# A change to a kernel

A Trainium2 kernel in Tile for eight cores. Each change is traced through the code before it is run; then its result is given, and at the end why.

## The inputs

From the reference program:

~~~python
D_MODEL = 2048
BATCH = 1
SEQ = 256
DEPTH = 1
HEAD_DIM = 128
N_HEADS_DSA = 8
N_HEADS_MOBA = 8
KV_LATENT = 256
IDX_HEADS = 16
IDX_DIM = 64
DSA_TOPK_MAX = 256
MOBA_BLOCK = 256
MOBA_TOPK_MAX = 3
N_MEM = 256
N_HEADS_MEM = 4
D_FF = -(-8 * D_MODEL // (3 * 256)) * 256
ATTN_Q_BLOCK = 128
MOBA_Q_BLOCK = 64
DSA_WIDTH = N_HEADS_DSA * HEAD_DIM
MOBA_WIDTH = N_HEADS_MOBA * HEAD_DIM
MEM_WIDTH = N_HEADS_MEM * HEAD_DIM
SPLIT_SIZES = (DSA_WIDTH, KV_LATENT, IDX_HEADS * IDX_DIM, IDX_DIM, IDX_HEADS,
               MOBA_WIDTH, MOBA_WIDTH, MOBA_WIDTH, D_MODEL, D_MODEL)
IN_WIDTH = sum(SPLIT_SIZES)
ALPHA = (2.0 * DEPTH) ** 0.25
BETA = (8.0 * DEPTH) ** -0.25
LN_EPS = 1e-5
kernel_name = 'hybrid_dsa_moba_gated_deepnorm'
_drawn_inputs = setup_float32
def setup_float32(seed: int = 0) -> dict:
    key = jax.random.key(0)
    ks = jax.random.split(key, 20)
    f32 = jnp.float32
    def nrm(k, shape, scale):
        return jax.random.normal(k, shape, f32) * scale
    v_off = sum(SPLIT_SIZES[:7])
    col_scale = jnp.ones((IN_WIDTH,), f32).at[v_off:v_off + MOBA_WIDTH].set(BETA)
    kv_scale = jnp.ones((2 * MEM_WIDTH,), f32).at[MEM_WIDTH:].set(BETA)
    return {
        'x': nrm(ks[0], (BATCH, SEQ, D_MODEL), 1.0),
        'mem': nrm(ks[1], (BATCH, N_MEM, D_MODEL), 1.0),
        'w_in': nrm(ks[2], (DEPTH, D_MODEL, IN_WIDTH), D_MODEL ** -0.5) * col_scale,
        'b_gate': nrm(ks[3], (DEPTH, 2, D_MODEL), 0.02),
        'kv_norm_g': 1.0 + nrm(ks[4], (DEPTH, KV_LATENT), 0.02),
        'idx_k_norm_g': 1.0 + nrm(ks[5], (DEPTH, IDX_DIM), 0.02),
        'idx_k_norm_b': nrm(ks[6], (DEPTH, IDX_DIM), 0.02),
        'w_uk': nrm(ks[7], (DEPTH, N_HEADS_DSA, HEAD_DIM, KV_LATENT), HEAD_DIM ** -0.5),
        'w_uv': nrm(ks[8], (DEPTH, N_HEADS_DSA, KV_LATENT, HEAD_DIM), BETA * KV_LATENT ** -0.5),
        'w_o_dsa': nrm(ks[9], (DEPTH, DSA_WIDTH, D_MODEL), BETA * DSA_WIDTH ** -0.5),
        'w_o_moba': nrm(ks[10], (DEPTH, MOBA_WIDTH, D_MODEL), BETA * MOBA_WIDTH ** -0.5),
        'w_out': nrm(ks[11], (DEPTH, D_MODEL, D_MODEL), BETA * D_MODEL ** -0.5),
        'w_q_mem': nrm(ks[12], (DEPTH, D_MODEL, MEM_WIDTH), D_MODEL ** -0.5),
        'w_kv_mem': nrm(ks[13], (DEPTH, D_MODEL, 2 * MEM_WIDTH), D_MODEL ** -0.5) * kv_scale,
        'w_o_mem': nrm(ks[14], (DEPTH, MEM_WIDTH, D_MODEL), BETA * MEM_WIDTH ** -0.5),
        'w_ffn_in': nrm(ks[15], (DEPTH, D_MODEL, 2 * D_FF), BETA * D_MODEL ** -0.5),
        'w_ffn_out': nrm(ks[16], (DEPTH, D_FF, D_MODEL), BETA * D_FF ** -0.5),
        'ln_g': 1.0 + nrm(ks[17], (DEPTH, 3, D_MODEL), 0.02),
        'ln_b': nrm(ks[18], (DEPTH, 3, D_MODEL), 0.02),
    }
def setup_float32(seed=0):
    import zlib
    import numpy as np
    out = dict(_drawn_inputs(seed))
    spreads = {}
    factors = {'b_gate': 8.0, 'kv_norm_g': 8.0, 'idx_k_norm_g': 8.0, 'idx_k_norm_b': 8.0}
    for name, (base, spread) in spreads.items():
        noise = np.random.default_rng([zlib.crc32(name.encode()), seed]).standard_normal(out[name].shape)
        drawn = base * np.exp(spread * noise) if base else spread * noise
        out[name] = __import__('jax').numpy.asarray(drawn.astype(out[name].dtype))
    for name, factor in factors.items():
        out[name] = (out[name] * factor).astype(out[name].dtype)
    return out
def setup_inputs():
    return {k: jnp.asarray(v).astype(jnp.bfloat16) for k, v in setup_float32(0).items()}
~~~

## The kernel

This version passes the check below. Parts that the changes do not touch are left out, as marked.

~~~python
import contextlib
import numpy as np
import ml_dtypes
from concourse import mybir
import concourse.bass as bass
BF = mybir.dt.bfloat16
F32 = mybir.dt.float32
ALU = mybir.AluOpType
ACT = mybir.ActivationFunctionType
AX = mybir.AxisListType
G8 = [list(range(8))]
ALPHA = 2.0 ** 0.25
EPS = 1e-5
NEG = -1e30
TAKEN = -3e38
SCALE = 128.0 ** -0.5
def input_shard_spec():
    return {}
def _consts():
# ... lines 20 to 27 left out
    p = np.arange(128)
    for i in range(8):
        selq[i, p % 8 == i] = 1.0
    perm = np.zeros((128, 128), np.float32)
    perm[p, 8 * (p % 16) + p // 16] = 1.0
    cb = np.concatenate([eye, np.ones((128, 32), np.float32), dm[0], dm[1], selq, perm], 1)
    selr = np.zeros((128, 8, 128), np.float32)
    for c in range(8):
        for q in range(16):
            selr[q::16, c, 8 * q + c] = 1.0
# ... lines 38 to 44 stand in the diff
    pc[:, :, 5] = -0.5
    causal = np.zeros((8, 32, 256), np.float32)
    for c in range(8):
        j = c % 4
        pc[c, :, 0] = 2.0 ** -(2 * j + 1)
        pc[c, :, 1] = 2.0 ** -(2 * j + 2)
        pc[c, :, 2] = 1.0 if c >= 4 else 0.0
        pc[c, :, 3] = 0.0 if c >= 4 else 1.0
        for i in range(32):
            tt = 128 * (i // 16) + 16 * c + i % 16
            causal[c, i, tt + 1:] = NEG
    return (cb.astype(ml_dtypes.bfloat16), selr.reshape(128, 1024).astype(ml_dtypes.bfloat16),
            cf, pc, causal)
def kernel(tc, ins, outs):
    nc = tc.nc
    V, A, P, S, T = nc.vector, nc.scalar, nc.gpsimd, nc.sync, nc.tensor
    pid = nc.partition_id()
    isd = pid // 4
    half = pid % 2
    cb_np, selr_np, cf_np, pc_np, ca_np = _consts()
    t_cb = nc.inline_tensor(cb_np, name="t_cb")
    t_selr = nc.inline_tensor(selr_np, name="t_selr")
    t_cf = nc.inline_tensor(cf_np, name="t_cf")
    t_pc = nc.inline_tensor(pc_np, name="t_pc")
    t_ca = nc.inline_tensor(ca_np, name="t_ca")
    x = ins["x"][0]
    w_in = ins["w_in"][0].rearrange("(k p) c -> p k c", p=128)
    kview = lambda ap: ap.rearrange("(k p) c -> p k c", p=128)
    own2 = lambda ap: ap.rearrange("(r k p) c -> r p k c", p=128, k=2)[bass.ds(pid, 1)].rearrange("a p k c -> (a p) k c")
    def load(eng, out, in_, after=None):
        d = eng.dma_start(out, in_)
        for a in ([] if after is None else after if isinstance(after, list) else [after]):
            tc.add_manual_dep(d.ins, a.ins.name,
                              mybir.DependencyInfo(mybir.DependencyClass.Sync, mybir.DependencyReason.DATA),
                              reason="order of loads and exchanges")
        return d
    with contextlib.ExitStack() as stack:
        sb = stack.enter_context(tc.sbuf_pool(name="sb", bufs=1))
        wk = stack.enter_context(tc.sbuf_pool(name="wk", bufs=2))
# ... lines 84 to 87 left out
        def ps(name, dt=F32):
            return pp.tile([128, 512 if dt == F32 else 1024], dt, tag="ps", name=name)
        def rsqrt(out, in_, scale):
            n = out.shape[0]
            A.activation(out, in_, ACT.Ln, bias=eps[0:n], scale=scale)
            return A.activation(out, out, ACT.Exp, scale=-0.5)
        def exchange(name, o, i, **kw):
            with tc.collective(replica_groups=G8, shared_outs=[o], sems=1, stream=name) as cc:
                inc = cc.remote_dma_broadcast_einops(o, i, remote_sem=cc.sems[0], **kw)
                cc.wait_inc(cc.sems[0], inc, acquire=[o])
        stack.enter_context(tc.manual_schedule(engines={mybir.EngineType.PE, mybir.EngineType.DVE, mybir.EngineType.SP, mybir.EngineType.Activation}))
        wz = sb.tile([128, 512], BF, name="wz")
        V.memset(wz[:], 0.0)
        wps = pwarm.tile([128, 512], F32, name="wps")
        def warm(n):
            for _ in range(n):
                T.matmul(wps[:], wz[:, 0:128], wz[:], start=True, stop=True)
        A.preload_act_table_set("natural_log_exp_and_others")
        onef = sb.tile([8, 128], F32, name="onef")
        V.memset(onef[:], 1.0 / 2048)
# ... lines 108 to 111 left out
        wb = [ea.tile([128, 16, 256], BF, name=f"wb{i}") for i in range(3)]
        wga = ea.tile([128, 16, 512], BF, name="wga")
        idt = sb.tile([128, 160], BF, name="idt")
        A.dma_start(idt[:], t_cb[:, 0:160])
# ... lines 116 to 118 left out
            (A if i % 2 else S).dma_start(xn[:, :, 512 * i:512 * i + 512], xv[:, :, 512 * i:512 * i + 512])
        pc = sb.tile([128, 6], F32, name="pc")
        eps = pc[:, 4:5]
        A.dma_start(pc[:], t_pc[bass.ds(pid, 1)].rearrange("a p c -> (a p) c"))
        prk = ea.tile([2, 128], BF, name="prk")
        for j in range(2):
            A.dma_start(prk[0:1, 64 * j:64 * j + 64], ins["idx_k_norm_g"][:, :])
        jj = pid % 4
        off1 = S.snap(jj * 256 + 3408 - isd * 2128)
        off2 = S.snap(jj * 256 + 2384 - isd * 2384)
# ... lines 129 to 140 stand in the diff
        P.dma_start(prm[0:32, :], ins["ln_g"][0, 0:2].rearrange("a (r c) -> (a r) c", c=128))
        P.dma_start(prm[32:64, :], ins["ln_b"][0, 0:2].rearrange("a (r c) -> (a r) c", c=128))
        P.dma_start(prm[64:96, :], ins["b_gate"][0].rearrange("a (r c) -> (a r) c", c=128))
        P.dma_start(prm[96:98, :], ins["kv_norm_g"][0].rearrange("(r c) -> r c", c=128))
        ca = ea.tile([32, 256], F32, name="ca")
        P.dma_start(ca[:], t_ca[bass.ds(pid, 1)].rearrange("a p c -> (a p) c"))
        idb = idt[:, 0:128]
        oneb = idt[:, 128:129]
        idf = cfa[:, 0:32]
        selhw = cfa[:, 32:64]
        warm(6)
        xT = ea.tile([128, 16, 256], BF, name="xT")
        for g in range(4):
            px = ps(f"px{g}", BF)
            for kk in range(4):
                for t in range(2):
                    T.transpose(px[:, 256 * kk + 128 * t:256 * kk + 128 * t + 128],
                                xn[:, t, 512 * g + 128 * kk:512 * g + 128 * kk + 128], idb)
            for hf, cp in ((0, V.tensor_copy), (1, A.copy)):
# ... lines 160 to 162 left out
        for k in range(16):
            for c in range(2):
                T.matmul(pb1[c][:, 0:256], wb[0][:, k, 128 * c:128 * c + 128], xT[:, k, :], start=k == 0, stop=k == 15)
        xoT = ea.tile([128, 16, 32], BF, name="xoT")
        V.tensor_copy(xoT[:].rearrange("p k (b q) -> p k b q", b=2),
                      xT[:].rearrange("p k (b s q) -> p k b s q", b=2, s=8)[:, :, :, bass.ds(pid, 1), :].rearrange("p k b s q -> p k b (s q)"))
        qcp = []
        for c in range(2):
            for ho in range(2):
# ... lines 172 to 174 left out
                qcp.append((V.tensor_copy if c == 0 else A.copy)(dst, src))
        qr = sb.tile([128, 8, 128], F32, name="qr", tag="qr")
        exchange("qx", qr[:], qs[:].rearrange("p s a c t -> p s (a c t)"), rearrange="R p S f -> S p R f")
        qT = ea.tile([128, 2, 256], BF, name="qT")
        pb2 = [ps(f"pb2{c}") for c in range(2)]
        def block2(c, k0, k1):
            for k in range(k0, k1):
                T.matmul(pb2[c][:, 0:256], wb[1][:, k, 128 * c:128 * c + 128], xT[:, k, :], start=k == 0, stop=k == 15)
            if k1 == 16:
                A.mul(qT[:, c, :], pb2[c][:, 0:256], SCALE)
        pt = ps("pt", BF)
# ... lines 186 to 193 stand in the diff
        st6 = ea.tile([32, 6], F32, name="st6")
        mv = ea.tile([32, 2], F32, name="mv")
        rs = ea.tile([32, 1], F32, name="rs")
        V.bn_stats(st6[:], pkw[0:32, 0:64])
        V.bn_aggr(mv[:], st6[:])
        rsqrt(rs[:], mv[:, 1:2], 1.0)
        kn2 = ea.tile([32, 2, 64], F32, name="kn2")
# ... lines 201 to 207 stand in the diff
        kcp = V.tensor_scalar(ksnd[:], pkT[:, 0:32], kgc[:, 0:1], kgc[:, 1:2], ALU.mult, ALU.add)
        kall = sb.tile([128, 256], F32, name="kall")
        exchange("kx", kall[:], ksnd[:], repeat="R p (b q) -> S p (b R q)", sizes=dict(b=2))
        pcol = sb.tile([128, 98], F32, name="pcol")
        V.tensor_copy(pcol[:], pt[:, 0:98])
        wsc = ea.tile([128, 4], F32, name="wsc")
        for ho in range(2):
            for hh in range(2):
                b0 = 64 * ho + 32 * hh
# ... lines 217 to 224 stand in the diff
        S.dma_start(wuk[:], ins["w_uk"][0, bass.ds(hoff, 2)].rearrange("h p c -> p h c"))
        wuv = ea.tile([128, 2, 2, 128], BF, name="wuv")
        for h in range(2):
            S.dma_start(wuv[:, :, h, :], ins["w_uv"][0, bass.ds(hoff + h, 1)].rearrange("a (k p) d -> p (a k) d", p=128))
        cb = ea.tile([128, 512], BF, name="cb")
        S.dma_start(cb[:], t_cb[:, 160:672])
        dm = [cb[:, 0:256], cb[:, 256:512]]
        c256 = S.snap(pid * 256)
        for g in range(2):
# ... lines 234 to 239 stand in the diff
        hb = sb.tile([128, 4], F32, name="hb")
        V.tensor_scalar(hb[:], own[:, 8:12], -1.0, None, ALU.mult)
        own_gb1 = sb.tile([128, 2, 2], BF, name="own_gb1")
        V.tensor_copy(own_gb1[:, :, 0], own[:, 0:2])
        V.tensor_copy(own_gb1[:, :, 1], own[:, 4:6])
        ab = sb.tile([128, 8], F32, name="ab")
        V.tensor_scalar(ab[:, 4:6], own[:, 0:2], ALPHA, None, ALU.mult)
        V.tensor_scalar(ab[:, 6:8], own[:, 4:6], ALPHA, None, ALU.mult)
        V.tensor_tensor(ab[:, 0:2], ab[:, 4:6], own[:, 2:4], ALU.mult)
        V.tensor_tensor(ab[:, 2:4], ab[:, 6:8], own[:, 2:4], ALU.mult)
        sI = sb.tile([128, 3, 128], BF, name="sI")
# ... lines 251 to 257 stand in the diff
            T.matmul(p_[:, 0:256], qr[:, 4 + j, :], kall[:], start=True, stop=True)
            rl = wk.tile([128, 256], F32, name="rl", tag="wa")
            A.activation(rl[:], p_[:, 0:256], ACT.Relu)
            if j == 0:
# ... lines 262 to 272 stand in the diff
            m8 = wk.tile([32, 8], F32, name="m8")
            V.max(m8[:], sc[:])
            V.match_replace(sc[:], m8[:], sc[:], TAKEN)
        msn = ea.tile([32, 256], BF, name="msn")
        mlast = V.tensor_scalar(msn[:], sc[:], -2e38, NEG, ALU.is_gt, ALU.mult)
        msk = sb.tile([128, 2, 256], BF, name="msk")
        exchange("mx", msk[:], msn[:], repeat="R (b p) f -> S (R p) b f", sizes=dict(b=2))
        wo = [sb.tile([128, 8, 256], BF, name=f"wo{i}") for i in range(2)]
        load(S, wo[0][:], kview(ins["w_o_moba"][0])[:, :, bass.ds(c256, 256)], after=mlast)
        S.dma_start(wo[1][:], kview(ins["w_o_dsa"][0])[:, :, bass.ds(c256, 256)])
        wout = sb.tile([128, 16, 256], BF, name="wout")
        for h in range(2):
            S.dma_start(wout[:, 8 * h:8 * h + 8, :], kview(ins["w_out"][0])[:, 8 * h:8 * h + 8, bass.ds(c256, 256)])
        w1b = sb.tile([128, 16, 896], BF, name="w1b")
        wf = kview(ins["w_ffn_in"][0])
        wfo = ins["w_ffn_out"][0]
        f0 = S.snap(pid * 704)
        def load_w1b(u, h, after=None):
            k = slice(4 * h, 4 * h + 4)
            load(S, w1b[:, k, 448 * u:448 * u + 448], wf[:, k, bass.ds(f0 + 5632 * u + 256, 448)], after=after)
# ... lines 293 to 297 left out
        for t in range(2):
            p_ = ps(f"pb3{t}")
            for k in range(16):
                T.matmul(p_[:, 0:256], xT[:, k, 128 * t:128 * t + 128], wb[2][:, k, :], start=k == 0, stop=k == 15)
            junk = wk.tile([128, 256], F32, name="junk", tag="wa")
            A.activation(junk[:], p_[:, 0:256], ACT.Square, accum_out=ssq[:, t:t + 1])
            rsqrt(rsc[:, t:t + 1], ssq[:, t:t + 1], 1.0 / 256)
            A.mul(rsc[:, t:t + 1], rsc[:, t:t + 1], pc[:, 2:3])
            A.mul(cn[:, t, :], p_[:, 0:256], rsc[:, t:t + 1])
            A.mul(vm[:, t, :], p_[:, 0:256], pc[:, 3:4])
        gt = sb.tile([128, 2, 2, 256], F32, name="gt")
        pgt = {}
        def gate(g, c, k0, k1):
            if k0 == 0:
                pgt[g, c] = ps(f"pgt{g}{c}")
            p_ = pgt[g, c]
            for k in range(k0, k1):
                T.matmul(p_[:, 0:256], wga[:, k, 256 * g + 128 * c:256 * g + 128 * c + 128], xT[:, k, :], start=k == 0, stop=k == 15)
            if k1 == 16:
                A.activation(gt[:, g, c, :], p_[:, 0:256], ACT.Exp, bias=hb[:, 2 * g + c:2 * g + c + 1], scale=-1.0)
        pw = ps("pw", BF)
        for h in range(2):
            for c in range(2):
                T.transpose(pw[:, 256 * h + 128 * c:256 * h + 128 * c + 128], wuk[:, h, 128 * c:128 * c + 128], idb)
        wukT = ea.tile([128, 2, 2, 128], BF, name="wukT")
        A.copy(wukT[:].rearrange("p h c d -> p (h c d)"), pw[:, 0:512])
        gate(0, 0, 0, 10)
        pcT = ps("pcT", BF)
        for t in range(2):
            for c in range(2):
                T.transpose(pcT[:, 256 * c + 128 * t:256 * c + 128 * t + 128], cn[:, t, 128 * c:128 * c + 128], idb)
        for c in range(2):
            A.mul(cnT[:, c, :], pcT[:, 256 * c:256 * c + 256], pcol[:, 96 + c:97 + c])
# ... lines 331 to 333 left out
        for h in range(2):
            p_ = ps(f"pk{h}")
            for c in range(2):
                T.matmul(p_[:, 0:256], wukT[:, h, c, :], cnT[:, c, :], start=c == 0, stop=False)
            T.matmul(p_[:, 0:256], idb, kTm[:, h, :], start=False, stop=True)
            A.copy(kT[:, h, :], p_[:, 0:256])
# ... lines 340 to 358 left out
        def soft_max(h):
            for t in range(2):
# ... lines 361 to 363 left out
                V.tensor_reduce(nm[:, i:i + 1], d, AX.X, ALU.max, negate=True)
                A.activation(pr[h][:, 128 * t:128 * t + n], d, ACT.Exp, bias=nm[:, i:i + 1], accum_out=sm[:, i:i + 1])
        def soft_n(h, t):
            i = 2 * h + t
            d = pr[h][:, 128 * t:128 * t + 128 * (t + 1)]
            V.reciprocal(sm[:, i:i + 1], sm[:, i:i + 1])
            V.tensor_scalar(d, d, sm[:, i:i + 1], None, ALU.mult)
        def soft_t(h):
            pT = ps(f"pT{h}", BF)
            for i in range(3):
                T.transpose(pT[:, 128 * i:128 * i + 128], pr[h][:, 128 * i:128 * i + 128], idb)
            V.tensor_copy(prT[h][:], pT[:, 0:384])
        def att(h):
# ... lines 377 to 379 left out
            o = A.copy(oT[:, h, :], o_[:, 0:256])
            exchange(f"ox{h}", oa[h][:], oT[:, h, :], repeat="R p f -> S p R f")
            return o
        def gate_fin(g):
            V.tensor_scalar(gt[:, g], gt[:, g], 1e38, 1.0, ALU.min, ALU.add)
            A.activation(gt[:, g], gt[:, g], ACT.Ln)
            A.activation(gt[:, g], gt[:, g], ACT.Exp, scale=-1.0)
        ksd = sb.tile([128, 8, 512], BF, name="ksd", tag="snd")
        krv = sb.tile([128, 8, 512], BF, name="krv", tag="rcv")
        ksv = ksd[:].rearrange("p (h j) f -> p h j f", j=2)
        kvl = [None]
        def mem_k(h):
            p_ = ps(f"pmk{h}")
            for c in range(2):
                T.matmul(p_[:, 0:256], wkv[:, c, 128 * h:128 * h + 128], mT[:, c, :], start=c == 0, stop=c == 1)
            A.copy(ksv[:, h, 0, 0:256], p_[:, 0:256])
            P.tensor_copy(ksv[:, h, 1, 0:256], ksv[:, h, 0, 0:256])
        def mem_v(t):
            p_ = ps(f"pmv{t}")
            for c in range(2):
                T.matmul(p_[:], mT[:, c, 128 * t:128 * t + 128], wkv[:, c, 512:1024], start=c == 0, stop=c == 1)
            for j, cp in ((0, A.copy), (1, V.tensor_copy)):
                kvl[0] = cp(ksv[:, :, j, 256 + 128 * t:384 + 128 * t], p_[:].rearrange("p (h d) -> p h d", h=4))
        soft_max(0)
        soft_max(1)
        for t in range(2):
            p_ = ps(f"pv{t}")
            for c in range(2):
                T.matmul(p_[:, 0:256], cnT[:, c, 128 * t:128 * t + 128], wuv[:, c, :, :].rearrange("p h d -> p (h d)"), start=c == 0, stop=False)
            T.matmul(p_[:, 0:256], idb, vm[:, t, :], start=False, stop=True)
            A.copy(vv[:, t, :], p_[:, 0:256])
        gate(0, 1, 4, 14)
        soft_n(0, 0)
        soft_n(0, 1)
        soft_t(0)
        gate(0, 1, 14, 16)
        gate(1, 0, 0, 6)
        soft_n(1, 0)
        soft_n(1, 1)
        att(0)
# ... lines 420 to 429 stand in the diff
        xw = sb.tile([128, 2, 256], F32, name="xw")
        P.tensor_scalar(xw[:], xT[:, bass.ds(pid * 2, 2), :], ALPHA, None, ALU.mult)
        xwg = sb.tile([128, 2, 256], F32, name="xwg")
        for c in range(2):
            P.tensor_scalar(xwg[:, c, :], xw[:, c, :], own[:, c:c + 1], None, ALU.mult)
        early.close()
        la = stack.enter_context(tc.sbuf_pool(name="la", bufs=1, reuse_waits="tile"))
        w2 = la.tile([128, 6, 2048], BF, name="w2")
        w1a = la.tile([128, 16, 512], BF, name="w1a")
# ... lines 439 to 445 stand in the diff
        for h in range(2):
            if h == 1:
                pm = ps("pm", BF)
                for c in range(2):
                    for t in range(2):
                        T.transpose(pm[:, 256 * c + 128 * t:256 * c + 128 * t + 128], mo[:, t, 128 * c:128 * c + 128], idb)
                mT = sb.tile([128, 2, 256], BF, name="mT")
                A.copy(mT[:].rearrange("p c t -> p (c t)"), pm[:, 0:512])
            for c in range(2):
# ... lines 455 to 457 left out
        for c in range(2):
            t1 = wk.tile([128, 256], F32, name="mt1", tag="wa")
            t2 = wk.tile([128, 256], F32, name="mt2", tag="wb")
            V.tensor_tensor(t1[:], pab[c][0][:, 0:256], gt[:, 1, c, :], ALU.mult)
            V.tensor_tensor(t2[:], pab[c][1][:, 0:256], gt[:, 0, c, :], ALU.mult)
            mgl = V.tensor_tensor(mg[:, c, :], t1[:], t2[:], ALU.add)
            exchange(f"mg{c}", ma[c][:], mg[:, c, :], repeat="R p f -> S p R f")
        wq = sb.tile([128, 2, 512], BF, name="wq")
        load(S, wq[:], own2(ins["w_q_mem"][0]), after=mgl)
        for h in range(4):
            mem_k(h)
        for t in range(2):
            mem_v(t)
# ... lines 471 to 477 stand in the diff
        for j in range(2):
            V.tensor_copy(z1g[:, :, j, 128:130], own_gb1[:])
        py = [ps(f"py{c}") for c in range(2)]
        for hf in range(2):
            for c in range(2):
                for r in range(8):
# ... lines 484 to 495 stand in the diff
                T.matmul(p2[:], onef[:], sa[:], start=True, stop=True)
            else:
                for i in range(2):
                    T.matmul(p2[:], oneh[:], sa[:, i, :], start=i == 0, stop=i == 1)
            return p2
        def stat_full(name, p2):
            mu = sb.tile([128, 256], F32, name="mu" + name)
            rst = sb.tile([128, 256], F32, name="rst" + name)
            muc = A.mul(mu[:], p2[:, 0:256], -1.0)
            A.square(rst[:], p2[:, 0:256])
            V.tensor_tensor(rst[:], p2[:, 256:512], rst[:], ALU.subtract)
            rsqrt(rst[:], rst[:], 1.0)
            return mu, rst, muc
        qlast = [None, None]
        qsd = la.tile([128, 8, 130], BF, name="qsd")
        pq = [ps(f"pq{h}") for h in range(4)]
        psta = ps("psta")
        for c in range(2):
            jt = lambda a: a.rearrange("p (j t) -> p j t", j=2)
            V.tensor_tensor(z1[:, c, :], xw[:, c, :], py[c][:, 0:256], ALU.add)
            V.scalar_tensor_tensor(z1g[:, c, :, 0:128], jt(py[c][:, 0:256]), own[:, c:c + 1], jt(xwg[:, c, :]), ALU.mult, ALU.add)
            A.copy(zb[:, c, 0, :], z1[:, c, :])
            A.square(zb[:, c, 1, :], z1[:, c, :])
# ... lines 519 to 559 stand in the diff
        smm = sb.tile([128, 1], F32, name="smm_")
# ... lines 561 to 585 stand in the diff
            T.matmul(om_[:, 0:128], kvm[:, 256 + 128 * i:384 + 128 * i], pmT[:, 128 * i:128 * i + 128], start=i == 0, stop=i == 1)
        om = sb.tile([128, 128], BF, name="om_s")
# ... lines 588 to 594 stand in the diff
        za = [sb.tile([128, 8, 258], BF, name=f"za{c}", tag=f"big{c}") for c in range(2)]
        for c in range(2):
            P.tensor_copy(za[c][:, :, 256:258].rearrange("p r g -> p g r"),
                          pcol[:, 0:64].rearrange("p (g l r c) -> p l c g r", g=2, l=2, c=2)[:, 1, c])
        warm(5)
        pwm = [ps(f"pwm{c}") for c in range(2)]
        for c in range(2):
            for h in range(4):
                T.matmul(pwm[c][:, 0:256], wom[:, h, 128 * c:128 * c + 128], oma[:, 2 * h:2 * h + 2, :].rearrange("p j t -> p (j t)"), start=h == 0, stop=h == 3)
        pstb = ps("pstb")
        for c in range(2):
            V.scalar_tensor_tensor(z2g[:, c, :], pwm[c][:, 0:256], own[:, 2 + c:3 + c], x1g[:, c, :], ALU.mult, ALU.add)
# ... lines 607 to 644 stand in the diff
        def fev(p_):
            bw = wk.tile([128, 2], F32, name="bw")
            A.copy(bw[:], p_[:, 256:258])
            t1 = wk.tile([128, 256], F32, name="ft1", tag="wa")
            V.scalar_tensor_tensor(t1[:], mu2[:], bw[:, 0:1], p_[:, 0:256], ALU.mult, ALU.add)
            V.tensor_tensor(t1[:], t1[:], rst2[:], ALU.mult)
            return t1, bw
        def wcol(m, u):
            if m < 2:
                return lambda k: w1a[:, k, 256 * u + 128 * m:256 * u + 128 * m + 128]
            return lambda k: w1b[:, k, 448 * u + 128 * (m - 2):448 * u + 128 * (m - 2) + 128]
        def fout(m, pg_, pu_):
            tg, bg = fev(pg_)
            sg = wk.tile([128, 256], F32, name="sg", tag="wb")
            A.activation(sg[:], tg[:], ACT.Silu, bias=bg[:, 1:2])
# ... lines 660 to 666 stand in the diff
        mu2, rst2, _ = stat_full("b", stat_bcast("b", sa2))
        fout(0, pg0, pu0)
        def ftile(m):
            pp2 = []
            for u in range(2):
                p_ = ps(f"pf{'gu'[u]}{m}")
                for hf in range(2):
                    fmm(p_, wcol(m, u), hf)
                pp2.append(p_)
            fout(m, *pp2)
        ftile(1)
        x2t = la.tile([128, 2, 256], F32, name="x2t", tag="x1")
        x2s = la.tile([128, 2, 256], BF, name="x2s")
        for c in range(2):
            P.tensor_tensor(x2t[:, c, :], z2[:, c, :], mu2[:], ALU.add)
            P.tensor_tensor(x2t[:, c, :], x2t[:, c, :], rst2[:], ALU.mult)
            P.tensor_scalar(x2t[:, c, :], x2t[:, c, :], own[:, 2 + c:3 + c], own[:, 6 + c:7 + c], ALU.mult, ALU.add)
            P.tensor_scalar(x2s[:, c, :], x2t[:, c, :], ALPHA, None, ALU.mult)
# ... lines 685 to 689 left out
        for b in range(2):
            for c in range(2):
                T.transpose(px2[:, 256 * b + 128 * c:256 * b + 128 * c + 128], x2s[:, c, 128 * b:128 * b + 128], idb)
        x2k = la.tile([128, 512], BF, name="x2k")
        A.copy(x2k[:], px2[:, 0:512])
        x2r = sb.tile([128, 512], BF, name="x2r")
        exchange("x2", x2r[:], x2k[:], rearrange="R (S q) f -> S (R q) f")
# ... lines 697 to 700 left out
        sg = wk.tile([128, 256], F32, name="sgt", tag="wb")
        A.activation(sg[64:128, :], tt[0:64, :], ACT.Silu, bias=bt[0:64, 1:2])
        V.scalar_tensor_tensor(hT[64:128, 5, :], tt[64:128, :], bt[64:128, 1:2], sg[64:128, :], ALU.add, ALU.mult)
        g3 = la.tile([128, 2, 256], BF, name="g3")
        p_ = ps("pg3")
        T.matmul(p_[:], cq[:], g3r[:].rearrange("p a f -> p (a f)"), start=True, stop=True)
        A.copy(g3[:].rearrange("p a f -> p (a f)"), p_[:])
# ... lines 708 to 714 left out
        z3 = [None, None]
        fsl = [None]
        def fo_mm(b, e0, e1, last_apart=False, hook=None):
            pf = {e: ps(f"pf{b}{e}") for e in range(e0, e1)}
            for part in ((0, 5), (5, 6)) if last_apart else ((0, 6),):
                for e in range(e0, e1):
                    for i in range(*part):
                        if hook is not None and i == 3:
                            hook()
                        T.matmul(pf[e][:, 0:256], hT[:, korder[i], 128 * b:128 * b + 128], w2[:, korder[i], 256 * e:256 * e + 256], start=i == 0, stop=i == 5)
            for e in range(e0, e1):
                fsl[0] = (A.copy if e % 2 == 0 else V.tensor_copy)(fs[:, b, 256 * e:256 * e + 256], pf[e][:, 0:256])
        def fo_x(b, e0, e1):
            f = slice(256 * e0, 256 * e1)
            exchange(f"fx{b}{e0}", frt[:, b, f], fs[:, b, f], rearrange="R (S q) f -> S (R q) f")
        def z_mm(b, e0, e1):
            if z3[b] is None:
                z3[b] = ps(f"z3{b}")
                T.matmul(z3[b][:, 0:256], perm[:], x2r[:, 256 * b:256 * b + 256], start=True, stop=False)
            for e in range(e0, e1):
# ... lines 735 to 752 stand in the diff
            V.scalar_tensor_tensor(yb[:], y3[:], r3[:, 0:1], g3[:, 1, :], ALU.mult, ALU.add)
            return yb
        def store(b, yb):
            with tc.collective(replica_groups=G8, shared_outs=[yo[b][:]], sems=2, stream=f"yx{b}") as cc:
                for i in range(2):
                    r = slice(64 * i, 64 * i + 64)
                    cc.remote_dma_broadcast_einops(yo[b][r], yb[r], remote_sem=cc.sems[i], repeat="R p f -> S p R f")
                for i in range(2):
                    cc.wait_inc(cc.sems[i], 16, acquire=[yo[b][64 * i:64 * i + 64]])
# ... lines 762 to 782 left out
        for o, i in pend:
            load(S, o, i, after=fsl[0])
# ... lines 785 to 788 left out
~~~

## The check

Each version is built for the chip and then run in the instruction-level simulator with its race detector on. The run must end, and the outputs must be finite and agree with the reference within bounds. A version can fail by a data race, a semaphore race, a deadlock, NaN or inf, wrong values, a read of memory that it has not written, or a refusal by the build. The simulator fills memory that was never written with NaN and refuses most reads of bytes that still belong to an earlier tile. Tile gives a tile its slot at its first write; tiles of one tag take their slots in the order in which the code first writes them, while other ready work may be reordered; a deadlock over slots is found when the kernel is built. The race detector takes semaphore waits and drains, with what follows from them, as order. Queue order serves between TensorE's matmuls and transposes, except in the row-tile case below; on another engine it does not order a compute instruction's write after an earlier compute instruction's read, whatever the distance. It also counts as data races, when nothing orders them, two engines on one PSUM bank and 32-partition quadrant, reads included; two matmuls from different row tiles of one tiling mode into one bank and quadrant; and two Pool instructions in which different Q7 cores both read or both write the same 16 partitions, the cores being counted from each operand's start partition. A wait on an engine's compute instruction covers its earlier compute instructions. Most reads of SBUF or PSUM bytes last written under another tensor's name are refused, padding included.

## Change 1, to the kernel above

~~~diff
--- before.py
+++ after.py
@@ -38,7 +38,7 @@
     selhw = (np.arange(128)[:, None] % 32 == np.arange(32)[None, :]).astype(np.float32)
     comb = np.zeros((128, 128), np.float32)
     for i in range(128):
-        comb[i, p // 8 == i // 8] = 1.0 / 2048
+        comb[i, p // 8 == i // 8] = 1.0 / 8
     cf = np.concatenate([eye[:, 0:32], selhw, comb], 1)
     pc = np.zeros((8, 128, 6), np.float32)
     pc[:, :, 4] = EPS
@@ -129,12 +129,11 @@
         off3 = S.snap(jj * (1 - isd) * 256 + 4432 - isd * 3408)
         for h in range(4):
             S.dma_start(wb[0][:, 4 * h:4 * h + 4, :], w_in[:, 4 * h:4 * h + 4, bass.ds(off1, 256)])
-        for j in range(2):
-            S.dma_start(prk[1:2, 64 * j:64 * j + 64], ins["idx_k_norm_b"][:, :])
-        S.dma_start(wb[1][:, 0:4, :], w_in[:, 0:4, bass.ds(off2, 256)])
         kw = ea.tile([128, 16, 80], BF, name="kw")
         S.dma_start(kw[:], w_in[:, :, 2304:2384])
-        S.dma_start(wb[1][:, 4:8, :], w_in[:, 4:8, bass.ds(off2, 256)])
+        S.dma_start(wb[1][:, 0:8, :], w_in[:, 0:8, bass.ds(off2, 256)])
+        for j in range(2):
+            P.dma_start(prk[1:2, 64 * j:64 * j + 64], ins["idx_k_norm_b"][:, :])
         cfa = sb.tile([128, 64], F32, name="cfa")
         P.dma_start(cfa[:], t_cf[:, 0:64])
         prm = ea.tile([98, 128], BF, name="prm")
@@ -186,8 +185,6 @@
         T.transpose(pt[:, 98:100], prk[:], idb[0:2, 0:2])
         kgc = ea.tile([128, 2], F32, name="kgc")
         V.tensor_copy(kgc[:], pt[:, 98:100])
-        block2(0, 0, 4)
-        block2(1, 0, 4)
         pkw = ps("pkw")
         for k in range(16):
             T.matmul(pkw[0:32, 0:80], xoT[:, k, :], kw[:, k, :], start=k == 0, stop=k == 15)
@@ -201,7 +198,7 @@
         for i in range(2):
             V.tensor_scalar(kn2[:, i, :], pkw[0:32, 0:64], mv[:, 0:1], rs[:, 0:1], ALU.subtract, ALU.mult)
         pkT = ps("pkT")
-        block2(0, 4, 6)
+        block2(0, 0, 6)
         T.transpose(pkT[:, 0:32], kn2[:].rearrange("p a d -> p (a d)"), idf[0:32, :])
         T.transpose(pt[:, 0:98], prm[:], idb[0:98, 0:98])
         ksnd = ea.tile([128, 32], F32, name="ksnd")
@@ -217,8 +214,8 @@
                 V.tensor_copy(wsc[b0:b0 + 32, :], pkw[0:32, 64:80].rearrange("p (j h) -> p h j", j=4)[:, 2 * hh + ho, :])
         for c in range(2):
             A.mul(kTm[:, c, :], pb1[c][:, 0:256], pc[:, 3:4])
-        load(S, wb[1][:, 8:16, :], w_in[:, 8:16, bass.ds(off2, 256)], after=kcp)
-        load(S, wb[2][:, 0:8, :], w_in[:, 0:8, bass.ds(off3, 256)])
+        load(S, wb[1][:, 8:16, :], w_in[:, 8:16, bass.ds(off2, 256)], after=qcp)
+        load(S, wb[2][:, 0:8, :], w_in[:, 0:8, bass.ds(off3, 256)], after=kcp)
         S.dma_start(wb[2][:, 8:16, :], w_in[:, 8:16, bass.ds(off3, 256)])
         hoff = S.snap(jj * 2)
         wuk = ea.tile([128, 2, 256], BF, name="wuk")
@@ -234,6 +231,10 @@
             for h in range(2):
                 S.dma_start(wga[:, 8 * h:8 * h + 8, 256 * g:256 * g + 256],
                             w_in[:, 8 * h:8 * h + 8, bass.ds(c256 + 5456 + 2048 * g, 256)])
+        mo = sb.tile([128, 2, 256], BF, name="mo")
+        load(S, mo[:], ins["mem"][0].rearrange("(t p) c -> p t c", p=128)[:, :, bass.ds(c256, 256)])
+        wkv = sb.tile([128, 2, 1024], BF, name="wkv")
+        S.dma_start(wkv[:], own2(ins["w_kv_mem"][0]))
         own = sb.tile([128, 12], F32, name="own")
         V.tensor_copy(own[:].rearrange("p (a c) -> p a c", c=2),
                       pcol[:, 0:96].rearrange("p (a r c) -> p a r c", a=6, c=2)[:, :, bass.ds(pid, 1), :].rearrange("p a r c -> p a (r c)"))
@@ -251,7 +252,7 @@
         for i in range(3):
             P.tensor_scalar(sI[:, i, :], idb, pc[:, i:i + 1], None, ALU.mult)
         block2(0, 6, 8)
-        block2(1, 4, 8)
+        block2(1, 0, 8)
         acc = ea.tile([128, 256], F32, name="acc")
         for j in range(4):
             p_ = ps(f"plg{j}")
@@ -262,11 +263,11 @@
                 V.tensor_scalar(acc[:], rl[:], wsc[:, 0:1], None, ALU.mult)
             else:
                 V.scalar_tensor_tensor(acc[:], rl[:], wsc[:, j:j + 1], acc[:], ALU.mult, ALU.add)
-        block2(0, 8, 12)
+        block2(0, 8, 16)
+        block2(1, 8, 10)
         psc = ps("psc")
         T.matmul(psc[0:32, 0:256], selhw, acc[:], start=True, stop=True)
-        block2(0, 12, 16)
-        block2(1, 8, 16)
+        block2(1, 10, 16)
         sc = ea.tile([32, 256], F32, name="sc")
         V.tensor_tensor(sc[:], psc[0:32, 0:256], ca[:], ALU.add)
         for r in range(8):
@@ -420,10 +421,6 @@
         soft_t(1)
         gate(1, 0, 6, 16)
         olast = att(1)
-        mo = sb.tile([128, 2, 256], BF, name="mo")
-        load(S, mo[:], ins["mem"][0].rearrange("(t p) c -> p t c", p=128)[:, :, bass.ds(c256, 256)], after=olast)
-        wkv = sb.tile([128, 2, 1024], BF, name="wkv")
-        S.dma_start(wkv[:], own2(ins["w_kv_mem"][0]))
         gate(1, 1, 0, 16)
         gate_fin(0)
         gate_fin(1)
@@ -439,7 +436,8 @@
         def load_w1a(u, h, after=None):
             k = slice(8 * h, 8 * h + 8)
             load(S, w1a[:, k, 256 * u:256 * u + 256], wf[:, k, bass.ds(f0 + 5632 * u, 256)], after=after)
-        load_w1a(0, 0)
+        load_w1a(0, 0, after=olast)
+        load_w1a(0, 1)
         mg = sb.tile([128, 2, 256], BF, name="mg")
         ma = [sb.tile([128, 8, 256], BF, name=f"ma{c}", tag=f"ma{c}") for c in range(2)]
         pab = [[ps(f"pw{c}{i}") for i in range(2)] for c in range(2)]
@@ -471,7 +469,7 @@
         exchange("kv", krv[:], ksd[:], rearrange="R p S f -> S p R f")
         wom = sb.tile([128, 4, 256], BF, name="wom")
         load(S, wom[:], kview(ins["w_o_mem"][0])[:, :, bass.ds(c256, 256)], after=kvl[0])
-        load_w1a(0, 1)
+        load_w1a(1, 0)
         z1 = la.tile([128, 2, 256], F32, name="z1")
         zb = la.tile([128, 2, 2, 256], BF, name="zb", tag="zb")
         z1g = la.tile([128, 2, 2, 130], BF, name="z1g")
@@ -484,12 +482,6 @@
                     T.matmul(py[c][:, 0:256], wout[:, 2 * r + hf, 128 * c:128 * c + 128], ma[hf][:, r, :], start=(hf == 0 and r == 0), stop=(hf == 1 and r == 7))
         def stat_mm(p1, zb_, c):
             T.matmul(p1[0:1, :], oneb, zb_[:, c, :, :].rearrange("p a t -> p (a t)"), start=c == 0, stop=c == 1)
-        def stat_send(name, p1):
-            sl = la.tile([1, 512], F32, name="sl" + name, tag="sl")
-            slc = A.copy(sl[:], p1[0:1, :])
-            sa = sb.tile([8, 512], F32, name="sa" + name, tag="sa")
-            exchange("st" + name, sa[:], sl[:], repeat="R p f -> S (R p) f")
-            return sa, slc
         def stat_bcast(name, sa):
             p2 = ps("psb" + name)
             if name == "a":
@@ -519,41 +511,50 @@
             for h in range(4):
                 T.matmul(pq[h][:, 0:260], wq[:, c, 128 * h:128 * h + 128], z1g[:, c, :, :].rearrange("p j t -> p (j t)"), start=c == 0, stop=c == 1)
             stat_mm(psta, zb, c)
-        sa1, _ = stat_send("a", psta)
-        for h in range(4):
+        def q_send(h):
             qlast[h % 2] = (V.tensor_copy, A.copy)[h % 2](qsd[:, 2 * h:2 * h + 2, :].rearrange("p j t -> p (j t)"), pq[h][:, 0:260])
+        q_send(0)
+        q_send(1)
+        sl1 = la.tile([1, 512], F32, name="sl1", tag="sl")
+        V.tensor_copy(sl1[:, 0:256], psta[0:1, 0:256])
+        A.copy(sl1[:, 256:512], psta[0:1, 256:512])
+        sa1 = sb.tile([8, 512], F32, name="sa1", tag="sa")
+        exchange("sta", sa1[:], sl1[:], repeat="R p f -> S (R p) f")
+        q_send(2)
+        q_send(3)
         qrv = sb.tile([128, 8, 130], BF, name="qrv")
         exchange("qm", qrv[:], qsd[:], rearrange="R p S f -> S p R f")
-        load_w1a(1, 0, after=qlast)
-        load_w1a(1, 1)
+        load_w1a(1, 1, after=qlast)
         load_w1b(0, 0)
+        load_w1b(0, 1)
         kvm = sb.tile([128, 512], BF, name="kvm")
+        pkv = [ps(f"pkv{i}") for i in range(2)]
         def kv_sum(i):
-            p_ = ps(f"pkv{i}")
             for r in range(8):
-                T.matmul(p_[:, 0:256], idb, krv[:, r, 256 * i:256 * i + 256], start=r == 0, stop=r == 7)
-            A.mul(kvm[:, 256 * i:256 * i + 256], p_[:, 0:256], (-SCALE, 1.0)[i])
+                T.matmul(pkv[i][:, 0:256], idb, krv[:, r, 256 * i:256 * i + 256], start=r == 0, stop=r == 7)
+        def kv_ev(i):
+            A.mul(kvm[:, 256 * i:256 * i + 256], pkv[i][:, 0:256], (-SCALE, 1.0)[i])
         kv_sum(0)
-        hv = lambda a: a.rearrange("p (j t) -> p j t", j=2)[:, bass.ds(half, 1), :].rearrange("p j t -> p (j t)")
-        p2a = stat_bcast("a", sa1)
+        kv_ev(0)
+        ph = ps("psh")
+        T.matmul(ph[:, 0:256], onef[:], sa1[:].rearrange("p (a j t) -> p a j t", a=2, j=2)[:, :, bass.ds(half, 1), :].rearrange("p a j t -> p a (j t)"), start=True, stop=True)
         rsh = sb.tile([128, 128], F32, name="rsh")
-        A.square(rsh[:], hv(p2a[:, 0:256]))
-        V.tensor_tensor(rsh[:], hv(p2a[:, 256:512]), rsh[:], ALU.subtract)
+        muh = sb.tile([128, 128], F32, name="muh")
+        A.square(rsh[:], ph[:, 0:128])
+        V.tensor_tensor(rsh[:], ph[:, 128:256], rsh[:], ALU.subtract)
+        A.copy(muh[:], ph[:, 0:128])
         rsqrt(rsh[:], rsh[:], 1.0)
         pqq = ps("pqq")
         for r in range(8):
             T.matmul(pqq[:, 0:130], idb, qrv[:, r, :], start=r == 0, stop=r == 7)
-        pqs = sb.tile([128, 130], F32, name="pqs")
-        V.tensor_copy(pqs[:], pqq[:, 0:130])
-        gw = pqs[:, 128:130]
         q1 = sb.tile([128, 128], F32, name="q1")
         qm = sb.tile([128, 128], BF, name="qm")
         gwr = sb.tile([128, 128], BF, name="gwr")
-        V.scalar_tensor_tensor(q1[:], hv(p2a[:, 0:256]), gw[:, 0:1], pqs[:, 0:128], ALU.mult, ALU.subtract)
+        V.scalar_tensor_tensor(q1[:], muh[:], pqq[:, 128:129], pqq[:, 0:128], ALU.mult, ALU.subtract)
+        V.tensor_scalar(gwr[:], wz[:, 0:128], pqq[:, 129:130], None, ALU.subtract)
         V.tensor_tensor(qm[:], q1[:], rsh[:], ALU.mult)
-        V.tensor_scalar(gwr[:], wz[:, 0:128], gw[:, 1:2], None, ALU.subtract)
+        kv_sum(1)
         sm_ = ps("smm")
-        warm(1)
         T.matmul(sm_[:, 0:256], gwr[:], kvm[:, 0:256], start=True, stop=False)
         T.matmul(sm_[:, 0:256], qm[:], kvm[:, 0:256], start=False, stop=True)
         nmm = sb.tile([128, 1], F32, name="nmm")
@@ -561,25 +562,25 @@
         V.tensor_reduce(nmm[:], sm_[:, 0:256], AX.X, ALU.max, negate=True)
         pr_ = sb.tile([128, 256], BF, name="prm_")
         A.activation(pr_[:], sm_[:, 0:256], ACT.Exp, bias=nmm[:, 0:1], accum_out=smm[:, 0:1])
-        mu1, rst1, muc = stat_full("a", p2a)
+        V.reciprocal(smm[:], smm[:])
+        V.tensor_scalar(pr_[:], pr_[:], smm[:, 0:1], None, ALU.mult)
+        kv_ev(1)
+        p2a = stat_bcast("a", sa1)
+        mu1 = sb.tile([128, 256], F32, name="mua")
+        rst1 = sb.tile([128, 256], F32, name="rsta")
+        A.mul(mu1[:], p2a[:, 0:256], -1.0)
+        A.square(rst1[:], p2a[:, 0:256])
         x1 = la.tile([128, 2, 256], F32, name="x1", tag="x1")
         x1g = la.tile([128, 2, 256], F32, name="x1g", tag="z1g")
-        for c in range(2):
-            P.tensor_tensor(x1[:, c, :], z1[:, c, :], mu1[:], ALU.add)
-            P.tensor_tensor(x1[:, c, :], x1[:, c, :], rst1[:], ALU.mult)
-        kv_sum(1)
-        V.reciprocal(smm[:], smm[:])
-        V.tensor_scalar(pr_[:], pr_[:], smm[:, 0:1], None, ALU.mult)
-        warm(4)
-        for c in range(2):
-            A.activation(x1g[:, c, :], x1[:, c, :], ACT.Identity, bias=ab[:, 2 + c:3 + c], scale=ab[:, c:c + 1])
-        for c in range(2):
-            A.activation(x1[:, c, :], x1[:, c, :], ACT.Identity, bias=ab[:, 6 + c:7 + c], scale=ab[:, 4 + c:5 + c])
         pTm = ps("pTm", BF)
         for i in range(2):
             T.transpose(pTm[:, 128 * i:128 * i + 128], pr_[:, 128 * i:128 * i + 128], idb)
         pmT = sb.tile([128, 256], BF, name="pmT")
         V.tensor_copy(pmT[:], pTm[:, 0:256])
+        V.tensor_tensor(rst1[:], p2a[:, 256:512], rst1[:], ALU.subtract)
+        rsqrt(rst1[:], rst1[:], 1.0)
+        P.tensor_tensor(x1[:, 0, :], z1[:, 0, :], mu1[:], ALU.add)
+        P.tensor_tensor(x1[:, 0, :], x1[:, 0, :], rst1[:], ALU.mult)
         warm(1)
         om_ = ps("om")
         for i in range(2):
@@ -588,7 +589,12 @@
         omc = V.tensor_copy(om[:], om_[:, 0:128])
         oma = sb.tile([128, 8, 128], BF, name="oma", tag="qr")
         exchange("om", oma[:], om[:], repeat="R p f -> S p R f")
-        load_w1b(0, 1, after=omc)
+        V.tensor_tensor(x1[:, 1, :], z1[:, 1, :], mu1[:], ALU.add)
+        V.tensor_tensor(x1[:, 1, :], x1[:, 1, :], rst1[:], ALU.mult)
+        for c in range(2):
+            A.activation(x1g[:, c, :], x1[:, c, :], ACT.Identity, bias=ab[:, 2 + c:3 + c], scale=ab[:, c:c + 1])
+        for c in range(2):
+            A.activation(x1[:, c, :], x1[:, c, :], ACT.Identity, bias=ab[:, 6 + c:7 + c], scale=ab[:, 4 + c:5 + c])
         z2 = la.tile([128, 2, 256], F32, name="z2")
         zb2 = la.tile([128, 2, 2, 256], BF, name="zb2", tag="zb")
         z2g = la.tile([128, 2, 256], BF, name="z2g")
@@ -607,38 +613,8 @@
             exchange(f"z2{c}", za[c][:, :, 0:256], z2g[:, c, :], repeat="R p f -> S p R f")
         for c in range(2):
             V.tensor_tensor(z2[:, c, :], x1[:, c, :], pwm[c][:, 0:256], ALU.add)
-            A.copy(zb2[:, c, 0, :], z2[:, c, :])
-            A.square(zb2[:, c, 1, :], z2[:, c, :])
-            warm(1)
-            stat_mm(pstb, zb2, c)
-        sl2 = la.tile([1, 2, 512], BF, name="sl2", tag="sl")
-        A.copy(sl2[:, 0, :], pstb[0:1, :])
-        slb = V.tensor_tensor(sl2[:, 1, :], pstb[0:1, :], sl2[:, 0, :], ALU.subtract)
-        sa2 = sb.tile([8, 2, 512], BF, name="sa2", tag="sa")
-        exchange("stb", sa2[:], sl2[:], repeat="R p a f -> S (R p) a f")
-        load_w1b(0, 2, after=slb)
-        load_w1b(0, 3)
-        for h in range(4):
-            load_w1b(1, h)
-        for kk in range(5):
-            S.dma_start(w2[:, kk, :], wfo[bass.ds(f0 + 128 * kk, 128), :])
-        S.dma_start(w2[64:128, 5, :], wfo[bass.ds(f0 + 640, 64), :])
-        selr = la.tile([128, 8, 128], BF, name="selr")
-        S.dma_start(selr[:], t_selr[:, :].rearrange("p (a b) -> p a b", a=8))
-        comb = sb.tile([128, 128], F32, name="comb")
-        S.dma_start(comb[:], t_cf[:, 64:192])
-        perm = la.tile([128, 128], BF, name="perm")
-        S.dma_start(perm[:], t_cb[:, 800:928])
-        cq = sb.tile([8, 128], BF, name="cq")
-        S.dma_start(cq[:], t_cb[0:8, 672:800])
-        g3r = sb.tile([8, 2, 256], BF, name="g3r")
-        S.dma_start(g3r[:, 0, :], ins["ln_g"][0, 2].rearrange("(r c) -> r c", c=256))
-        S.dma_start(g3r[:, 1, :], ins["ln_b"][0, 2].rearrange("(r c) -> r c", c=256))
-        warm(1)
         hT = la.tile([128, 6, 256], BF, name="hT")
         w1t = la.tile([128, 16, 128], BF, name="w1t")
-        V.memset(w2[0:64, 5, :], 0.0)
-        V.memset(hT[0:64, 5, :], 0.0)
         def fmm(p_, wt, hf):
             for r in range(8):
                 T.matmul(p_[:, 0:258], wt(2 * r + hf), za[hf][:, r, :], start=(hf == 0 and r == 0), stop=(hf == 1 and r == 7))
@@ -660,7 +636,38 @@
             tu, bu = fev(pu_)
             V.scalar_tensor_tensor(hT[:, m, :], tu[:], bu[:, 1:2], sg[:], ALU.add, ALU.mult)
         pg0, pu0 = ps("pfg0"), ps("pfu0")
+        for c in range(2):
+            z2b = A.copy(zb2[:, c, 0, :], z2[:, c, :])
+            A.square(zb2[:, c, 1, :], z2[:, c, :])
+        load_w1b(0, 3, after=z2b)
+        warm(3)
+        stat_mm(pstb, zb2, 0)
         fmm(pg0, wcol(0, 0), 0)
+        stat_mm(pstb, zb2, 1)
+        sl2 = la.tile([1, 2, 512], BF, name="sl2", tag="sl")
+        A.copy(sl2[:, 0, :], pstb[0:1, :])
+        slb = V.tensor_tensor(sl2[:, 1, :], pstb[0:1, :], sl2[:, 0, :], ALU.subtract)
+        sa2 = sb.tile([8, 2, 512], BF, name="sa2", tag="sa")
+        exchange("stb", sa2[:], sl2[:], repeat="R p a f -> S (R p) a f")
+        load_w1b(1, 0, after=slb)
+        for h in range(1, 4):
+            load_w1b(1, h)
+        for kk in range(5):
+            S.dma_start(w2[:, kk, :], wfo[bass.ds(f0 + 128 * kk, 128), :])
+        S.dma_start(w2[64:128, 5, :], wfo[bass.ds(f0 + 640, 64), :])
+        selr = la.tile([128, 8, 128], BF, name="selr")
+        S.dma_start(selr[:], t_selr[:, :].rearrange("p (a b) -> p a b", a=8))
+        comb = sb.tile([128, 128], F32, name="comb")
+        S.dma_start(comb[:], t_cf[:, 64:192])
+        perm = la.tile([128, 128], BF, name="perm")
+        S.dma_start(perm[:], t_cb[:, 800:928])
+        cq = sb.tile([8, 128], BF, name="cq")
+        S.dma_start(cq[:], t_cb[0:8, 672:800])
+        g3r = sb.tile([8, 2, 256], BF, name="g3r")
+        S.dma_start(g3r[:, 0, :], ins["ln_g"][0, 2].rearrange("(r c) -> r c", c=256))
+        S.dma_start(g3r[:, 1, :], ins["ln_b"][0, 2].rearrange("(r c) -> r c", c=256))
+        V.memset(w2[0:64, 5, :], 0.0)
+        V.memset(hT[0:64, 5, :], 0.0)
         fmm(pu0, wcol(0, 1), 0)
         fmm(pg0, wcol(0, 0), 1)
         fmm(pu0, wcol(0, 1), 1)
@@ -735,18 +742,25 @@
                 T.matmul(z3[b][:, 0:256], selr[:, e, :], frt[:, b, 256 * e:256 * e + 256], start=False, stop=e == 7)
         pend = []
         m2 = [la.tile([128, 2], F32, name=f"m2{b}") for b in range(2)]
+        epc = la.tile([128, 2], F32, name="epc")
+        V.memset(epc[:, 0:1], 0.0)
+        V.memset(epc[:, 1:2], EPS)
+        pe = [None, None]
         def norm_a(b):
-            jk = wk.tile([128, 256], F32, name="jk", tag="wa")
-            V.tensor_reduce(m2[b][:, 0:1], z3[b][:, 0:256], AX.X, ALU.add)
-            A.activation(jk[:], z3[b][:, 0:256], ACT.Square, accum_out=m2[b][:, 1:2])
+            pe[b] = ps(f"pe{b}")
+            T.matmul(pe[b][:, 0:2], comb[:], epc[:], start=True, stop=False)
+            s6 = wk.tile([128, 6], F32, name="s6")
+            V.bn_stats(s6[:], z3[b][:, 0:256])
+            V.bn_aggr(m2[b][:], s6[:])
+            V.scalar_tensor_tensor(m2[b][:, 1:2], m2[b][:, 0:1], m2[b][:, 0:1], m2[b][:, 1:2], ALU.mult, ALU.add)
         def norm_b(b):
-            pe = ps(f"pe{b}")
-            T.matmul(pe[:, 0:2], comb[:], m2[b][:], start=True, stop=True)
-            me = wk.tile([128, 2], F32, name="me")
-            V.tensor_copy(me[:], pe[:, 0:2])
+            me = pe[b]
+            T.matmul(me[:, 0:2], comb[:], m2[b][:], start=False, stop=True)
+            nsq = wk.tile([128, 1], F32, name="nsq")
+            V.tensor_scalar(nsq[:], me[:, 0:1], me[:, 0:1], -1.0, ALU.mult, ALU.mult)
             r3 = wk.tile([128, 1], F32, name="r3")
-            V.scalar_tensor_tensor(r3[:], me[:, 0:1], me[:, 0:1], me[:, 1:2], ALU.mult, ALU.subtract)
-            rsqrt(r3[:], r3[:], -1.0)
+            A.activation(r3[:], me[:, 1:2], ACT.Ln, bias=nsq[:, 0:1])
+            A.activation(r3[:], r3[:], ACT.Exp, scale=-0.5)
             y3 = la.tile([128, 256], F32, name=f"y3{b}")
             yb = la.tile([128, 256], BF, name=f"yb{b}")
             V.scalar_tensor_tensor(y3[:], z3[b][:, 0:256], me[:, 0:1], g3[:, 0, :], ALU.subtract, ALU.mult)
~~~

### Trace

1. The hunks, in order.
   - Comb constant: 1/2048 becomes 1/8.
   - Start loads: the second `prk` row moves to `P`; `wb[1][:, 0:8]` loads in one DMA after `kw`.
   - `block2` is split differently (three hunks), with banks `pb2`, `pkw`, `pkT`, `psc`.
   - `wb[1]`/`wb[2]` loads wait on `qcp`/`kcp`.
   - `mo` and `wkv` load earlier; the old loads are removed.
   - `w1a` loads: (0,0) after `olast`, then (0,1); (1,0) follows `wom`; (1,1) follows `qlast`.
   - `stat_send` is removed; `sl1`/`sa1` are inlined; `q_send` is introduced.
   - `w1b` (0,1) moves up beside (0,0).
   - `kv_sum` is split from `kv_ev`; `ph`, `muh` are new; `pqs` is gone.
   - `x1` arithmetic moves around `pTm` and `om`; `load_w1b(0, 1, after=omc)` is removed.
   - The `zb2`, `pstb`, `sl2`, `sa2` block and the late loads move below `pg0`.
   - `norm_a`/`norm_b` use `bn_stats`, `epc` and an accumulating `pe[b]`.

2. Comb and norm. Is the scaling still right? `comb[i, p // 8 == i // 8] = 1.0 / 8` averages eight partitions. `bn_aggr` leaves (mean, var) over 256 values, and `scalar_tensor_tensor` turns var into mean*mean + var. The second matmul yields the mean and mean square over 8*256 = 2048 values. The first, over `epc` columns 0 and EPS, adds 8*EPS/8 = EPS to column 1. `nsq` is -(mean squared), so Ln sees var + EPS, and Exp at -0.5 gives the inverse root. The values agree.

3. `pe[b]` accumulation. The group opens with `start=True` and closes with `start=False, stop=True` on the same columns 0:2. Each `pe[b]` is its own bank tile, so an interleaved group in another bank clears nothing here, as the Trainium skill's PSUM page confines `first_mm` to one bank. `epc` is written fully by two memsets at columns 0 and 1. `comb` is loaded before that point. Closed.

4. `prk`. Row 1 is now written by `P.dma_start` in two pieces of 64, still before the transpose `T.transpose(pt[:, 98:100], prk[:], ...)`. Tile adds the wait. Closed.

5. `block2` coverage. c=0: 0-6, 6-8, 8-16. c=1: 0-8, 8-10, 10-16. Each k runs once, start at k=0, evacuation at 16. `wb[1]` is loaded 0:8 and 8:16. Complete.

6. `mo` and `wkv`. Both are `sb` tiles with a single load each, placed before the old place of use; readers `pm` and `mem_k` come later. Shapes are unchanged. Closed.

7. `w1a` coverage. Calls: (0,0), (0,1), (1,0), (1,1). For u in 0..1 and h in 0..1, k spans 0:8 and 8:16, columns 256u to 256u+256. All four quarters of `[128, 16, 512]` are written. `olast` is defined before the first call. Complete.

8. Query path. Does `scalar_tensor_tensor(q1[:], muh[:], pqq[:, 128:129], pqq[:, 0:128], ...)` have two PSUM tensor inputs? `muh` is SBUF and `pqq[:, 128:129]` is a pointer scalar, which the Trainium skill's PSUM page does not count, so one PSUM tensor remains. `muh` and `rsh` are written from `ph[:, 0:128]` and `ph[:, 128:256]`. The rhs `sa1` viewed as (a j t) with j = `half` gives two runs of 128: mean and mean square. q1 = mu*gw - q, as before. `gwr` uses column 129 as before. Closed.

9. Statistics send. `sl1` 0:256 is written by `V`, 256:512 by `A`, from one bank of `psta`; Tile serialises two engines on one bank within a tensor. Both halves are written before the exchange. `sl2` of tag `sl` is 2*512*2 = 2048 bytes, equal to 512*4. Closed.

10. `x1`. c=0 runs on `P`, c=1 on `V`, each as add then multiply after `mu1`, `rst1`. `rst1` is subtracted and normalised before the first multiply. The `A.activation` lines that write `x1g` (tag `z1g`) and `x1` follow both halves. Closed.

11. PSUM order. First writes run `pkv0`, `psh`, `pqq`, `pkv1`, `smm`, `psba`, `pTm`, `om`; the evacuation of each is traced soon after. Then `pwm`, `pstb`, `pg0`, `pu0`. `stat_mm(pstb, zb2, 0)` and `(…, 1)` bracket `fmm(pg0, ...)`, in another bank. The pool's depth is in lines left out; no printed cycle appears.

12. `w1b` coverage. `load_w1b(u, h)` writes k = 4h..4h+4 and columns 448u..448u+448, so eight calls fill `[128, 16, 896]`. Before: (0,0); (0,1) after `omc`; (0,2) after `slb`; (0,3); (1,0) to (1,3): eight. After: `load_w1b(0, 0)`, `load_w1b(0, 1)`, `load_w1b(0, 3, after=z2b)`, `load_w1b(1, 0, after=slb)`, and `for h in range(1, 4)` gives (1,1), (1,2), (1,3). That is seven. Is (0,2) issued elsewhere? The hunk with `oma` removes `load_w1b(0, 1, after=omc)` and adds only `V` and `A` lines. Lines 595 to 606 are all printed and hold no load; the large hunk removes `load_w1b(0, 2, after=slb)` and adds it nowhere. The left-out lines are unchanged, and the old version issued (0,2) in the removed line. No printed line supplies it.

13. Consequence. `w1b[:, 8:12, 0:448]` is never written. It is an `sb` tile of its own name with no memset. `wcol(m, 0)` for m >= 2 returns `w1b[:, k, 128 * (m - 2):...]`, and `fmm` takes k = 2r + hf, so r=4, hf=0 reads k=8; r=4, hf=1 reads k=9; r=5 reads 10 and 11. `fout` writes `hT[:, m]`, and `hT` has six slots of which m=0 and m=1 are printed and slot 5 is the tail; the calls for m=2..4 are in left-out lines, but `fo_mm` reads all six. The gate weights for k=8..11 can therefore come only from unwritten bytes.

14. Remaining places. `w2`, `selr`, `perm`, `cq`, `g3r` moved as a block before their readers, and the `w2[0:64, 5]` memset moved with them. `z2b` is defined before its use as a dependency. Nothing else fails.

15. Forecast. Race and deadlock suspicions closed on printed lines, apart from the unseen pool depth. The missing (0,2) load is certain on every schedule: the feed-forward gate matmuls for m >= 2 read `w1b` bytes that no instruction wrote, and the first failure should be that read. NaN downstream would be its effect.

Verdict before the run: it reads memory that it has not written, or goes out of bounds (chance of passing: 3 in 100).

### Result

The version read memory that it had not written, or went out of bounds.

~~~text
concourse.bass_interp.WorkerFailure: Worker process crashed during simulation: 1 (exit code 1), 2 (exit code 1), 3 (exit code 1), 4 (exit code 1), 5 (exit code 1), 6 (exit code 1), 7 (exit code 1), 8 (exit code 1)
Worker 1 raised RuntimeError: Attempt to read data for sbuf tensor w1b_446 (id: 65) accessed memory that's uninitialized
(The other workers' errors are in this exception's `raised`, and on stderr.)
~~~

## Trying a fix

Steps 12 and 13 found it: the sbuf tensor `w1b_446` (id 65) in worker 1's message is `w1b`, whose block `w1b[:, 8:12, 0:448]` lost its only load. Restoring `load_w1b(0, 2)` after `omc` fills the gap between (0,1) and (0,3) and needs no other line changed.

~~~diff
--- before.py
+++ after.py
@@ -590,4 +590,5 @@
         oma = sb.tile([128, 8, 128], BF, name="oma", tag="qr")
         exchange("om", oma[:], om[:], repeat="R p f -> S p R f")
+        load_w1b(0, 2, after=omc)
         V.tensor_tensor(x1[:, 1, :], z1[:, 1, :], mu1[:], ALU.add)
         V.tensor_tensor(x1[:, 1, :], x1[:, 1, :], rst1[:], ALU.mult)
~~~

The eight calls of `load_w1b` then cover all of `w1b`, each block once and before its readers, for which Tile adds the waits. The load takes no new tile or PSUM bank, and its wait on `omc` stood in the earlier version on the same queue. The run stopped before its end, so a race or a wrong value in the new normalisation may still hide behind this fault; the recount of both norms found none. Chance of passing: 88 in 100.

The patched version passed the check.

The run confirms that the eighth call cures the fault: the program now writes the missing block. Nothing of the change is given up. The calls that read `w1b` stand in left-out lines, so that the load comes before them rests on the run that passed, not on printed code. A call just before `load_w1b(0, 3, after=z2b)` would also fill it. The run tested the change's hunks only together, which proves none of them alone, and the patched version was not run on a chip.

## Why change 1 failed

The rule that decides the case is the check's own: most reads of bytes that no instruction wrote are refused, the feed-forward gate matmuls' reads of `w1b` here among them. Before the change, the line `load_w1b(0, 2, after=slb)` protected these reads. A chip would be harmed too, by the code: the gate product would use whatever bytes lay there instead of those weights (not run).

The trace in hindsight. Steps 12 and 13 decided it, and they hold.

Step 1 is false in one count: "`block2` is split differently (three hunks)". Four hunks alter `block2` calls: the removed pair, `block2(0, 0, 6)`, `block2(1, 0, 8)`, and the one with `block2(0, 8, 16)`. It did not bear on the outcome.

Step 11 left the pool depth open, and step 13 placed the later tile calls in left-out lines. The first run shows that the build finished, so no deadlock over slots was found; the patched version ran to its end and passed.

To carry over. When a change reorders loads that fill one tile piece by piece, list every (index, index) call before and after and compare the two sets, since a call removed from one place and not added elsewhere leaves a block unwritten, unless another instruction writes it.
